# A change to a kernel

A Trainium2 kernel in Tile. Each change is traced through the code before it is run; then its result is given, and at the end why.

## The inputs

From the reference program:

~~~python
D_MODEL = 1024
BATCH = 1
SEQ = 512
DEPTH = 2
CHUNK = 64
Q_BLOCK = 128
N_MIXERS = 2
MEM_LEN = 256
MEM_WIDTH = D_MODEL // 4
MEM_HEADS = 4
MEM_HEAD_DIM = MEM_WIDTH // MEM_HEADS
TOKEN_WIDTH = D_MODEL - MEM_WIDTH
MIX_WIDTH = TOKEN_WIDTH + MEM_WIDTH
DIFF_HEAD_DIM = 64
DIFF_HEADS = TOKEN_WIDTH // (2 * DIFF_HEAD_DIM)
DIFF_PROJ = 3 * TOKEN_WIDTH + MEM_WIDTH
GLA_HEADS = 4
GLA_V_DIM = TOKEN_WIDTH // GLA_HEADS
GLA_K_DIM = GLA_V_DIM // 2
GLA_GATE_RANK = 16
GLA_GATE_TAU = 16.0
GLA_PROJ = 2 * GLA_HEADS * GLA_K_DIM + 2 * TOKEN_WIDTH + GLA_GATE_RANK + MEM_WIDTH
REL_BUCKETS = 32
REL_MAX_DIST = 128
D_FF = ((8 * D_MODEL // 3 + 127) // 128) * 128
CONV_WIDTH = 3
EPS = 1e-6
N_DIFF_LAYERS = (DEPTH + N_MIXERS - 1) // N_MIXERS
N_GLA_LAYERS = DEPTH // N_MIXERS
kernel_name = 'hybrid_diffattn_gla_memxattn_convffn'
_drawn_inputs = setup_inputs
def setup_inputs(seed: int = 0) -> dict:
    key = jax.random.key(seed)
    ks = jax.random.split(key, 21)
    f32 = jnp.float32
    def nrm(k, shape, scale):
        return jax.random.normal(k, shape, f32) * scale
    def gain(k, shape):
        return 1.0 + 0.05 * jax.random.normal(k, shape, f32)
    return {
        'x': nrm(ks[0], (BATCH, SEQ, D_MODEL), 1.0),
        'mem': nrm(ks[1], (BATCH, MEM_LEN, D_MODEL), 1.0),
        'rel_bias': nrm(ks[2], (REL_BUCKETS, DIFF_HEADS), 0.5),
        'attn_norm': gain(ks[3], (DEPTH, D_MODEL)),
        'ffn_norm': gain(ks[4], (DEPTH, D_MODEL)),
        'mem_norm': gain(ks[5], (DEPTH, D_MODEL)),
        'w_in_diff': nrm(ks[6], (N_DIFF_LAYERS, D_MODEL, DIFF_PROJ), D_MODEL ** -0.5),
        'diff_qk_norm': gain(ks[7], (N_DIFF_LAYERS, 2, DIFF_HEAD_DIM)),
        'diff_lambda': nrm(ks[8], (N_DIFF_LAYERS, 4, DIFF_HEAD_DIM), 0.1),
        'diff_out_norm': gain(ks[9], (N_DIFF_LAYERS, 2 * DIFF_HEAD_DIM)),
        'w_in_gla': nrm(ks[10], (N_GLA_LAYERS, D_MODEL, GLA_PROJ), D_MODEL ** -0.5),
        'gla_gate_w': nrm(ks[11], (N_GLA_LAYERS, GLA_GATE_RANK, GLA_HEADS * GLA_K_DIM), GLA_GATE_RANK ** -0.5),
        'gla_gate_b': nrm(ks[12], (N_GLA_LAYERS, GLA_HEADS * GLA_K_DIM), 0.1),
        'gla_out_norm': gain(ks[13], (N_GLA_LAYERS, GLA_V_DIM)),
        'w_mem_kv': nrm(ks[14], (DEPTH, D_MODEL, 2 * MEM_WIDTH), D_MODEL ** -0.5),
        'mem_qk_norm': gain(ks[15], (DEPTH, 2, MEM_HEAD_DIM)),
        'w_out': nrm(ks[16], (DEPTH, MIX_WIDTH, D_MODEL), MIX_WIDTH ** -0.5),
        'w_up': nrm(ks[17], (DEPTH, D_MODEL, 2 * D_FF), D_MODEL ** -0.5),
        'conv_w': nrm(ks[18], (DEPTH, CONV_WIDTH, 2 * D_FF), CONV_WIDTH ** -0.5),
        'conv_b': nrm(ks[19], (DEPTH, 2 * D_FF), 0.02),
        'w_down': nrm(ks[20], (DEPTH, D_FF, D_MODEL), D_FF ** -0.5),
    }
def setup_inputs(seed=0):
    import zlib
    import numpy as np
    out = dict(_drawn_inputs(seed))
    spreads = {}
    factors = {'mem_norm': 8.0,
     'gla_gate_b': 3.493,
     'gla_out_norm': 12.316,
     'mem_qk_norm': 8.0,
     'conv_b': 2.956}
    for name, (base, spread) in spreads.items():
        noise = np.random.default_rng([zlib.crc32(name.encode()), seed]).standard_normal(out[name].shape)
        drawn = base * np.exp(spread * noise) if base else spread * noise
        out[name] = __import__('jax').numpy.asarray(drawn.astype(out[name].dtype))
    for name, factor in factors.items():
        out[name] = (out[name] * factor).astype(out[name].dtype)
    return out
~~~

## The kernel

This version passes the check below. Parts that the changes do not touch are left out, as marked.

~~~python
import math
from bisect import bisect
from collections import deque
from contextlib import ExitStack
from itertools import cycle
import concourse.bass as bass
import concourse.tile as tile
from concourse import mybir
from concourse._compat import with_exitstack
F32 = mybir.dt.float32
F32R = mybir.dt.float32r
I32 = mybir.dt.int32
AF = mybir.ActivationFunctionType
ALU = mybir.AluOpType
AX = mybir.AxisListType
PSUM = bass.MemoryType.PSUM
DRAM = bass.MemoryType.DRAM
D = 1024
S = 512
KT = D // 128
NB = S // 128
MEM = 256
DFF = 2816
NJ = 2 * DFF // 128
EPS = 1e-6
LAM_INIT = 0.8 - 0.6 * math.exp(-0.3 * 0)
WTILE = 1024
HALVES = (6, 5)
XS = 36
WB = 6
TOGETHER = (((0, 2), (0, 0)), ((0, 3),), ((0, 1), (1, 1)), ((1, 2), (1, 0)), ((1, 3),))
NT = 3 * len(TOGETHER)
VNAMES = ('v0', 'v0', 'v2')
SCRIPT = """
# ... lines 35 to 41 left out
    L7 M8 3.5 T6 F0 3.64 b0
    V5 T7 8.42 V6 s1 N5 N4 F1
    L9 V7 P4 b2 4.45 T8 T9 s2 3.0
    L10 V8 3.55 X P5 q0
    L11 b3 V9 T10 4.2
    L12 F2 V10 s3 T11 3.8 q1 k0
    L13 3.15 l0 V11 T12 3.65
    L14 F3 t0 3.3 V12 T13 t1 l1 3.9 T14 l2 t2 2.3 O k1 t3 s4 l3 v0 t4 V13 V14 t6 t5 1.3 t7 F4 v1 s5 F5 6.15 ! 4.55
"""
ORDER = (('v', 0), ('qk', 1), ('kv', 0), ('qk', 2), ('vm', 2), ('kv', 1))
GLA = ("""
# ... lines 53 to 71 left out
PASS = ([[(0, (0, 1, 2)), (1, (0, 1, 2)), (2, (0, 1, 2)), (3, (0, 1, 2))],
# ... lines 73 to 75 left out
def _pieces():
    plan = []
    def piece(key, name, i, ks, *ranges):
        plan.append((key, name, i, ks, ranges))
    for l in range(2):
# ... lines 81 to 95 left out
        else:
            w = "w_in_gla"
            piece(("gm", 1), w, 0, K8, (2304, 2576))
            for c in range(5):
                piece(("g", c), w, 0, K8, (512 * c, min(512 * c + 512, 2304)))
        for i, part in enumerate(PASS[l]):
            for c, ks in part:
                piece(("o", l, i, c), "w_out", l, ks, (256 * c, 256 * c + 256))
        base = 0
        for nq in HALVES:
            for q in range(base, base + nq):
                piece(("ua", l, q), "w_up", l, K8, (256 * q, 256 * q + 256))
                piece(("ug", l, q), "w_up", l, K8, (DFF + 256 * q, DFF + 256 * q + 256))
            for c in range(4):
                piece(("dn", l, base, c), "w_down", l, tuple(range(2 * base, 2 * base + 2 * nq)),
                      (256 * c, 256 * c + 256))
            base += nq
    return plan
def _blocks():
    out = []
    for key, name, i, ks, ranges in _pieces():
        w = sum(b - a for a, b in ranges)
        step = WTILE // w
        out.append([(name, i, ks[j:j + step], ranges, w) for j in range(0, len(ks), step)])
    return out
class Filler:
    def __init__(self):
        self.q = deque()
        self.credit = 0.0
    def add(self, cost, fn):
        self.q.append((cost, fn))
    def mark(self, name):
        self.q.append((0.0, name))
    def _pop(self):
        cost, fn = self.q.popleft()
        if isinstance(fn, str):
            return fn
        fn()
        self.credit -= cost
        return None
    def fill(self, us):
        self.credit = min(self.credit, 0.0) + us
        while self.q and (self.credit > 0 or isinstance(self.q[0][1], str)):
            self._pop()
    def need(self, name):
        if any(fn == name for _, fn in self.q):
            credit = self.credit
            while self._pop() != name:
                pass
            self.credit = credit
    def flush(self):
        while self.q:
            self._pop()
        self.credit = 0.0
@with_exitstack
def trunk(ctx, tc, head_d, x_t, mem_t, wpack, cols_a_d, cols_d, conv_d, gate_d, rel_bias, diff_lambda, consts, onehot, out):
    nc = tc.nc
    mm = nc.tensor.matmul
    V, A, G = nc.vector, nc.scalar, nc.gpsimd
    perm = ctx.enter_context(tc.tile_pool(name="perm", bufs=1))
    xs = ctx.enter_context(tc.tile_pool(name="xs", bufs=1))
    wp = ctx.enter_context(tc.tile_pool(name="wp", bufs=2))
    cp = ctx.enter_context(tc.tile_pool(name="cp", bufs=4))
    ps = ctx.enter_context(tc.tile_pool(name="ps", bufs=2, space=PSUM))
    dr = ctx.enter_context(tc.tile_pool(name="dr", bufs=1, space=DRAM))
    ctx.enter_context(tc.manual_schedule(engines={mybir.EngineType.PE}))
    def bank(tag):
        return ps.tile([128, 512], F32, name=f"ps_{tag}", tag=tag)
    def xtile():
        return xs.tile([128, S], F32, name="xt", tag="xs", bufs=XS)
    def split_tiles(pool=None, tag="xs", bufs=XS):
        pool = pool or xs
        return (pool.tile([128, S], F32R, name=tag + "h", tag=tag, bufs=bufs),
                pool.tile([128, S], F32R, name=tag + "l", tag=tag, bufs=bufs))
    def small(name, bufs=None):
        return cp.tile([128, 16], F32, name=name, tag=name, bufs=bufs)
    def blk(b, w=128):
        return slice(w * b, w * b + w)
    C = perm.tile([128, 536], F32, name="C")[:, :512]
    ident = C[:, 0:128]
    MP, MF = C[:, 128:256].bitcast(I32), C[:, 256:384].bitcast(I32)
    eps = perm.tile([128, 1], F32, name="eps")
    V.memset(eps, EPS)
    def transpose(dst, src):
        n = src.shape[0]
        nc.tensor.transpose(dst, src, ident[:n, :n])
    def tables(name):
        tc.keep_in_program_order(A.preload_act_table_set(name))
    def newton(v, y, t):
        V.tensor_mul(t, y, y)
        V.scalar_tensor_tensor(t, t, -0.5, v, op0=ALU.mult, op1=ALU.mult)
        V.scalar_tensor_tensor(y, t, 1.5, y, op0=ALU.add, op1=ALU.mult)
# ... lines 188 to 190 left out
        V.tensor_scalar(v, src, inv, EPS, op0=ALU.mult, op1=ALU.add)
# ... lines 192 to 203 left out
    plan, blocks, made = _pieces(), _blocks(), []
    at = [0]
    def split_weights(c, raw, hi, lo, pin=False):
        ins = A.copy(hi[:, c], raw[:, c])
        if pin:
            tc.keep_in_program_order(ins)
        V.tensor_sub(lo[:, c], raw[:, c], hi[:, c].bitcast(F32))
    def raw_tile():
        return wp.tile([128, WTILE], F32, name="raw", tag="raw", bufs=3)
    def load_raw(raw, n):
        nc.sync.dma_start(raw[:, :n], wpack[at[0], :, :n])
        at[0] += 1
        return raw
    order = [(i, len(b[2]), b[4]) for i, piece in enumerate(blocks) for b in piece]
    first_of = [sum(len(q) for q in blocks[:i]) for i in range(len(blocks) + 1)]
    done, raw_q = [0], deque()
    def ahead():
        while len(raw_q) < 3 and done[0] + len(raw_q) < len(order):
            _, n, w = order[done[0] + len(raw_q)]
            raw_q.append(load_raw(raw_tile(), n * w))
    def make_block(raws=None):
        i, n, w = order[done[0]]
        if raws is None:
            ahead()
            raw = raw_q.popleft()
        else:
            raw = raws.pop(0)
        done[0] += 1
        while len(made) <= i:
            made.append([])
        hi, lo = (wp.tile([128, WTILE], F32R, name=t, tag=t, bufs=WB) for t in ("whi", "wlo"))
        split_weights(slice(0, n * w), raw, hi, lo, i == 2)
        made[i] += [(hi[:, blk(j, w)], lo[:, blk(j, w)]) for j in range(n)]
        if raws is None:
            ahead()
    used = [0]
    def weights(key, by_block=False):
        i = used[0]
        assert plan[i][0] == key, (plan[i][0], key)
        limit = first_of[i] + WB if by_block else first_of[min(i + 2, len(plan))]
        while done[0] < min(max(limit, first_of[i + 1]), len(order)):
            make_block()
        used[0] += 1
        parts, made[i] = made[i], None
        return parts
    def freed(i, k):
        if k in [sum(len(b[2]) for b in blocks[i][:j + 1]) - 1 for j in range(len(blocks[i]))] and done[0] < len(order):
            make_block()
    def split(hi, lo, src, gain):
        A.activation(hi, src, AF.Copy, scale=gain)
        V.scalar_tensor_tensor(lo, src, gain, hi.bitcast(F32), op0=ALU.mult, op1=ALU.subtract)
    F = Filler()
    def gemm(sh, sl, nb, key, w, evac, hook=None, late=False, spare=False):
        got, open_ = [], {}
        piece = [q[0] for q in plan].index(key)
        def unit(b, k0, k1):
            if not got:
                got.extend(weights(key, True))
            if k0 == 0:
                open_[b] = bank("tp" if spare and b == 0 else "lg" if late and b > 1 else "mm")[:, :w]
            p = open_[b]
            for k in range(k0, k1):
# ... lines 266 to 278 left out
        for b, k in units:
            F.add(6 * w / 2370.0, lambda b=b, k=k: unit(b, k, k + 2))
    def product(p, parts, n, pairs, ids=None):
        ids = range(len(parts)) if ids is None else ids
        first, last = (ids[0], ids[-1]) if len(ids) == len(parts) else (0, len(parts) - 1)
        for i in ids:
            (hi, lo), (bh, bl) = parts[i], pairs[i]
            mm(p, hi[:, blk(n)], bh, start=i == first, stop=False)
            mm(p, hi[:, blk(n)], bl, start=False, stop=False)
            mm(p, lo[:, blk(n)], bh, start=False, stop=i == last)
    xT = [None] * KT
    xh, xl = [None] * KT, [None] * KT
    xres = dr.tile([KT, 128, S], F32, name="xres")
    bias_d = dr.tile([6, 640], F32, name="bias_d")
    cols_a = perm.tile([128, 32], F32, name="cols_a")
    cols = perm.tile([128, 26], F32, name="cols")
    cv = [perm.tile([128, 4, NJ], F32, name=f"cv{l}") for l in range(2)]
    nlam = perm.tile([128, 1], F32, name="nlam")
    kmT = [None, perm.tile([128, 2, MEM], F32, name="kmT1")]
    vm = [None, perm.tile([128, 2, MEM], F32, name="vm1")]
    r_x = perm.tile([128, 3, 4], F32, name="r_x")
    r_mem = perm.tile([128, 2], F32, name="r_mem")
    def col(i, t=cols):
        return t[:, i:i + 1]
    c_attn = lambda l, k: col(8 * l + k, cols_a)
    c_mem = lambda l, k: col(16 + 8 * l + k, cols_a)
    c_ffn = lambda l, k: col(8 * l + k)
# ... lines 306 to 310 left out
    def group_norm(pool, y, nb, ng, d, on_dve=False, pin=False):
        ss = small("ss")
        for b in range(0, nb, 2):
            sq = xtile()[:, :2 * ng * d]
            A.activation(sq, y[:, b:b + 2].rearrange("p b n -> p (b n)"), AF.Square)
            ins = V.reduce_sum(ss[:, b * ng:(b + 2) * ng], sq.rearrange("p (g d) -> p g d", d=d), axis=AX.X)
            if pin and b == 0:
                tc.keep_in_program_order(ins)
        r = rsqrt(ss[:, :nb * ng], nb * ng, 1.0 / d, on_dve)
        yv = y.rearrange("p b (g d) -> p (b g) d", d=d)
        V.tensor_mul(yv, yv, r.unsqueeze(2).to_broadcast([128, nb * ng, d]))
    def bias_parts(rb, rs):
        V.tensor_copy(rs[:64, :6], rb)
        V.tensor_sub(rs[32:64, :6], rb[32:64], rs[32:64, :6].bitcast(F32))
    def bias_rows(rs, oh):
        out = []
        for tag, c in (("lg", slice(0, 512)), ("tp", slice(512, 640))):
            p = bank(tag)[:, :c.stop - c.start]
            mm(p, rs, oh[:, c], start=True, stop=True)
            out.append(p[:6])
        return out
    def lam(lv, lp):
        l2 = small("l2", 1)[:, :2]
        lv4 = lv.rearrange("p (a c b) -> p a c b", a=2, c=2)
        V.tensor_mul(lp, lv4[:, :, 0], lv4[:, :, 1])
        V.reduce_sum(l2, lp, axis=AX.X)
        A.activation(l2, l2, AF.Exp)
        V.scalar_tensor_tensor(nlam, l2[:, 1:2], -LAM_INIT, l2[:, 0:1], op0=ALU.add, op1=ALU.subtract)
    tables("natural_log_exp_and_others")
    memT = [xtile() for _ in range(4)]
    first = [bank("mm"), bank("mm"), bank("sm"), bank("sm")]
    def squares(src, acc):
        sq = xtile()
        A.activation(sq, src, AF.Square)
        if acc[0] is not None:
            V.tensor_add(sq, sq, acc[0])
        acc[0] = sq
    def token_rsqrt(tag, sq, nb, y, on_dve=False):
        p, ss = bank(tag), small("ss")[:, :nb]
        for b in range(nb):
            transpose(p[:, blk(b)], sq[:, blk(b)])
        V.reduce_sum(ss, p[:, :128 * nb].rearrange("p (b n) -> p b n", b=nb), axis=AX.X)
        return rsqrt(ss, nb, 1.0 / D, on_dve, y=y)
    def small_vectors():
        for c in (c_dq, c_mq(0), c_mq(1)):
            V.tensor_scalar_mul(c, c, 0.125)
        V.tensor_scalar_mul(c_do, c_do, 1.0 - LAM_INIT)
        for t in range(3):
            V.tensor_scalar_mul(c_go(t), c_go(t), 0.5)
        lam(lv, xtile()[:, 0:128].rearrange("p (a b) -> p a b", a=2))
    E = mybir.EngineType
    load = nc.sync.dma_start
    with tc.tile_pool(name="ini", bufs=1) as ip, tc.manual_schedule(engines={E.Activation, E.DVE, E.Pool, E.SP}):
        rb = ip.tile([64, 6], F32, name="rb")
        rs = ip.tile([128, 128], F32R, name="rs")
        oh_raw = ip.tile([64, 640], F32, name="oh_raw")
        oh = ip.tile([128, 640], F32R, name="oh")
# ... lines 368 to 374 left out
        raws = [ip.tile([128, WTILE], F32, name=f"raw{i}") for i in range(4)]
        for t in (blk(0, S // 2), blk(1, S // 2)):
            A.dma_start(raws[0][:, t], wpack[0, :, t])
        head = ip.tile([128, 32 + S], F32, name="head")
        for c in (slice(0, 32 + S // 2), slice(32 + S // 2, 32 + S)):
            load(head[:, c], head_d[:, c])
        xT[0] = head[:, 32:]
# ... lines 382 to 386 left out
        at[0] = 4
# ... lines 388 to 395 left out
        parts, acc, split_w = [], [None], [None]
        made.append(parts)
        done[0] = 4
        def operands(k):
            if k % 2 == 0:
                split_w[0] = [wp.tile([128, WTILE], F32R, name=n, tag=n, bufs=WB) for n in ("whi", "wlo")]
# ... lines 402 to 453 left out
    def mem_squares():
        for i in range(4):
            squares(memT[i], mem_acc)
        sq = mem_acc[0]
        V.tensor_add(sq[:, 0:256], sq[:, 0:256], sq[:, 256:512])
    def mem_kv(l):
        hs, ls = [None] * KT, [None] * KT
        km = [None]
        def operands(ks=range(KT)):
            if l == 0 and km[0] is None:
                mem_squares()
            if km[0] is None:
                km[0] = xtile().rearrange("p (b n) -> p b n", b=2)
            for k in ks:
                if k % 2 == 0:
                    mh, ml = split_tiles()
                c = blk(k % 2, 256)
                hs[k], ls[k] = mh[:, c], ml[:, c]
                split(hs[k], ls[k], memT[k // 2][:, c], c_mem(l, k))
        def ev(b, p):
            A.activation(km[0][:, b], p[:, :256], AF.Copy, scale=r_mem[:, b:b + 1])
            A.activation(vm[l][:, b], p[:, 256:], AF.Copy, scale=r_mem[:, b:b + 1])
        def keys(tag="lg"):
            F.need(f"kv{l}")
            p = bank(tag)
            for hp in range(2):
                for b in range(2):
                    transpose(p[:, 256 * hp + 128 * b:256 * hp + 128 * b + 128], km[0][:, b, blk(hp)])
            A.activation(kmT[l].rearrange("p a b -> p (a b)"), p, AF.Copy, scale=c_mk(l))
# ... lines 483 to 487 left out
    class MemAttn:
        def __init__(self, pool, l, qm, mix, on_dve):
            self.pool, self.l, self.qm, self.mix, self.on_dve = pool, l, qm, mix, on_dve
            self.live = {}
        def norm(self):
            group_norm(self.pool, self.qm, NB, 4, 64, self.on_dve, self.l == 1)
        def queries(self):
            self.qT = [xtile() for _ in range(2)]
            for hp in range(2):
                p = bank("tp")
                for b in range(NB):
                    transpose(p[:, blk(b)], self.qm[:, b, blk(hp)])
                A.activation(self.qT[hp], p, AF.Copy, scale=c_mq(self.l))
        def logits(self, *blocks):
            banks = [(bank(tag), bank(tag)) for _, tag in zip(blocks, ("lg", "sm") if self.l else ("lg", "tp"))]
            for b, pl in zip(blocks, banks):
                for hp in range(2):
                    for j in range(2):
                        hh = blk(j, 64)
                        mm(pl[j][:, blk(hp, 256)], self.qT[hp][hh, blk(b)], kmT[self.l][hh, hp], start=True, stop=True)
            for b, pl in zip(blocks, banks):
                self.softmax(b, pl)
        def softmax(self, b, pl):
            sm, rc = small("smm")[:, :4], small("rcm")[:, :4]
            for j in range(2):
# ... lines 513 to 522 left out
                self.live[2 * b + j] = pe
        def turn(self, u, tag="tp"):
            pe = self.live[u]
            pt = bank(tag)
            for t in range(4):
                transpose(pt[:, blk(t)], pe[:, blk(t)])
            pT = xtile()
            (V.tensor_copy if self.l or u % 2 == 0 else A.copy)(pT, pt)
            self.live[u] = pT
        def values(self, pair, tag="sm"):
            if pair == 0:
                self.out = [split_tiles() if self.l else split_tiles(self.pool, "mx", 4) for _ in range(2)]
# ... lines 535 to 547 left out
    def do(script, doing):
        for what in script.split():
            if what[0].isdigit():
                F.fill(float(what))
            else:
                doing[what[0]](int(what[1:] or 0))
    def diff_layer(pool, mix, acc):
        r = r_x[:, 0]
        qm = pool.tile([128, NB, MEM], F32, name="qm", bufs=1)
        kmT[0] = pool.tile([128, 2, MEM], F32, name="kmT0", bufs=1)
        vm[0] = pool.tile([128, 2, MEM], F32, name="vm0", bufs=1)
        vm1 = pool.tile([128, NB, 256], F32, name="v0", bufs=1)
        vv = pool.tile([128, NB, 512], F32, name="vv", bufs=1)
        vs = [vv[:, :, 0:256], vv[:, :, 256:512], vm1]
        qk = {}
        def halves(d0, d1):
            def ev(b, p):
                A.activation(d0[:, b], p[:, :256], AF.Copy, scale=r[:, b:b + 1])
                A.activation(d1[:, b], p[:, 256:], AF.Copy, scale=r[:, b:b + 1])
            return ev
        def project_qk(pr):
            qk[pr] = (pool.tile([128, NB, 256], F32, name="qs", bufs=1),
                      pool.tile([128, NB, 256], F32, name="ks", bufs=1))
            gemm(xh, xl, NB, ("qk", pr), 512, halves(*qk[pr]))
            F.mark(f"qk{pr}")
        heads, pairs, scales = {}, {}, {}
        def norms(pr, i):
            F.need(f"qk{pr}")
            group_norm(pool, qk[pr][i], NB, 4, 64)
        def prepare(h):
            pr, j = divmod(h, 2)
            t2 = []
            for src, g, nm in zip(qk[pr], (c_dq, c_dk), ("qT", "kT")):
                dst = pool.tile([128, S], F32, name=nm, bufs=3)
# ... lines 582 to 589 left out
        live = {}
        def members(t):
            pr, s = divmod(t, len(TOGETHER))
            out, at = [], 0
            for j, i in TOGETHER[s]:
                out.append((2 * pr + j, i, 4 * j + i, at))
                at += 128 * (i + 1)
            return pr, out, at
        def bias(h):
            bt = heads[h]["bt"] = pool.tile([128, S], F32, name="bt", bufs=2)
            src = bass.AP(tensor=bias_d.tensor, offset=bias_d[h].offset + 1, ap=[[1, 128], [1, 512]])
            nc.sync.dma_start(bt, src)
            G.memset(bt[0:64, 0:64], -1e30)
        def logits(t, tag="lg"):
            pr, group, _ = members(t)
            P = pairs[pr]
# ... lines 606 to 638 left out
        def turn(t):
            _, _, n = members(t)
            pt = bank("tp")
            for c in range(0, n, 128):
                transpose(pt[:, c:c + 128], live[t][:, c:c + 128])
            wT = xtile()
            A.copy(wT[:, :n], pt[:, :n])
            live[t] = wT
        def values(t):
            pr, group, _ = members(t)
            wT = live.pop(t)
            for h, i, _, at in group:
                H = heads[h]
# ... lines 652 to 660 left out
        def output(h, s0):
# ... lines 662 to 668 left out
            def scale():
                close()
                V.tensor_mul(rs, rs, y)
                o = heads[h]["o"] = pool.tile([128, NB, 128], F32, name="o", bufs=2)
                V.tensor_mul(o, po.rearrange("p (b d) -> p b d", d=128),
                                     rs.unsqueeze(2).to_broadcast([128, NB, 128]))
            scales[h] = scale
        def finish(h):
            p = bank("tp")
            for b in range(NB):
                transpose(p[:, blk(b)], heads[h]["o"][:, b])
            mh, ml = split_tiles()
            split(mh, ml, p, c_do)
            mix[h] = (mh, ml)
        qk[0] = (pool.tile([128, NB, 256], F32, name="qs", bufs=1),
                 pool.tile([128, NB, 256], F32, name="ks", bufs=1))
# ... lines 685 to 690 left out
        ops, keys = [None] * 2, [None] * 2
# ... lines 692 to 704 left out
        last = []
# ... lines 706 to 716 left out
    def gla_layer(pool, mix, acc):
        r = r_x[:, 2]
        qm = pool.tile([128, NB, MEM], F32, name="qm", bufs=1)
        q = pool.tile([128, NB, 384], F32, name="q", bufs=1)
        k = pool.tile([128, NB, 384], F32, name="k", bufs=1)
        v = pool.tile([128, NB, 768], F32, name="gv", bufs=1)
        rr = pool.tile([128, NB, 768], F32, name="rr", bufs=1)
# ... lines 724 to 728 left out
        def scales():
            token_rsqrt("sm", acc[0], NB, r_x[:, 2], True)
            V.tensor_scalar_mul(rq[:, :NB], r, 96.0 ** -0.5)
            V.tensor_scalar_mul(rh[:, :NB], r, 0.5)
        def copy(dst, src, b, sc=r):
            A.activation(dst, src, AF.Copy, scale=sc[:, b:b + 1])
        def ev_gl(b, p):
            copy(gl[:, b, :16], p[:, :16], b)
            copy(qm[:, b], p[:, 16:], b)
        def ev_r(b, p, off, w):
            th = xtile()[:, :w]
            d = rr[:, b, off:off + w]
            A.activation(th, p, AF.Tanh, scale=rh[:, b:b + 1])
            copy(d, p, b)
            V.scalar_tensor_tensor(d, th, 1.0, d, op0=ALU.add, op1=ALU.mult)
        def ev0(b, p):
            copy(q[:, b], p[:, :384], b, rq)
            copy(k[:, b, :128], p[:, 384:], b)
        def ev1(b, p):
            copy(k[:, b, 128:], p[:, :256], b)
            copy(v[:, b, :256], p[:, 256:], b)
# ... lines 750 to 763 left out
        gw = gate_raw[0]
        A.copy(gw3, gw)
        V.tensor_sub(gw3[64:96], gw[64:96], gw3[64:96].bitcast(F32))
        def turn_gate(i):
            p = bank("tp")
            for b in range(NB):
                transpose(p[:, blk(b)], gl[:, b])
            A.copy(gl3[0:16], p[:16])
            A.copy(gl3[64:80], p[:16])
            V.tensor_sub(gl3[32:48], p[:16], gl3[0:16].bitcast(F32))
# ... lines 774 to 777 left out
        def decay_sums(h):
            pz = bank(("lg", "sm")[h % 2])
            mm(pz[:96], gw3[:, blk(h, 96)], gl3, start=True, stop=True)
            t, la = xtile()[:96], xtile()[:96]
            A.activation(t, pz[:96], AF.Abs)
            A.activation(t, t, AF.Exp, scale=-1.0)
            A.activation(t, t, AF.Ln, bias=1.0)
            V.scalar_tensor_tensor(la, pz[:96], 0.0, t, op0=ALU.min, op1=ALU.subtract)
            sums[h] = pool.tile([96, S], F32, name=f"gs{h}", bufs=1)
            V.tensor_tensor_scan(sums[h], keep, la, 0.0, op0=ALU.mult, op1=ALU.add)
# ... lines 788 to 795 left out
        sv = s.rearrange("p (b n) -> p b n", b=NB)
# ... lines 797 to 811 left out
        def products(h):
# ... lines 813 to 819 left out
            x = qx[h] = pool.tile([96, NB, 192], F32, name="qx", bufs=2)
# ... lines 821 to 827 left out
        def scores(h):
            pp = bank("lg")
            for b in range(NB):
                mm(pp[:, blk(b)], ke[:, blk(b)], qi[:, blk(b)], start=True, stop=True)
            V.copy_predicated(sv, MF.unsqueeze(1).to_broadcast([128, NB, 128]),
                              pp.rearrange("p (b n) -> p b n", b=NB))
        def past_scores(h, b2):
            pp = bank("lg")
            for b in (2 * b2, 2 * b2 + 1):
                mm(pp[:, blk(b % 2, 192)], ki[:, blk(b)], qx[h][:, b], start=True, stop=True)
            pv = pp[:, :384].rearrange("p (b c n) -> p b c n", b=2, c=3)
            V.copy_predicated(
                sv[:, 2 * b2:2 * b2 + 2].rearrange("p b (c n) -> p b c n", c=2),
                MP.rearrange("p (c n) -> p c n", c=2).unsqueeze(1).to_broadcast([128, 2, 2, 64]), pv[:, :, 0:3:2])
            A.copy(sv[0:64, 2 * b2:2 * b2 + 2, 64:128], pv[0:64, :, 1])
        def turn_keys(h):
            pt = bank("tp")
            for b in range(3):
                transpose(pt[:, blk(b, 96)], ed[:, blk(b)])
            kd[h] = pool.tile([128, 3, 96], F32, name="kd", bufs=1)
            A.copy(kd[h].rearrange("p b d -> p (b d)"), pt[:, :288])
        state = {}
        def states(h, b2):
# ... lines 851 to 856 left out
            for b in bs:
                sl = p[:96, blk(b % 2, 192)]
                sn = pool.tile([96, 192], F32, name="st", bufs=4)
# ... lines 860 to 864 left out
        def outputs(h, b2):
            hv = blk(h, 192)
            if b2 == 0:
                o_[h] = pool.tile([128, NB, 192], F32, name="go", bufs=2)
            po = bank("sm")
            for b in (2 * b2, 2 * b2 + 1):
                oc = blk(b % 2, 192)
                mm(po[:, oc], s[:, blk(b)], v[:, b, hv], start=True, stop=b == 0)
                if b:
                    mm(po[:, oc], qx[h][:, b, 0:128], state[b - 1], start=False, stop=True)
            A.copy(o_[h][:, 2 * b2:2 * b2 + 2].rearrange("p b d -> p (b d)"), po[:, :384])
        rn = {}
        def norm(h):
            ss = small("ss")[:, :NB]
            for b in range(0, NB, 2):
                sq = xtile()[:, :384]
                A.activation(sq, o_[h][:, b:b + 2].rearrange("p b n -> p (b n)"), AF.Square)
                V.reduce_sum(ss[:, b:b + 2], sq.rearrange("p (g d) -> p g d", d=192), axis=AX.X)
            rn[h] = rsqrt(ss, NB, 1.0 / 192, True, y=small("rs0")[:, :NB])
        def gate(h):
            F.need(f"r{h // 2}")
            for b in range(NB):
                hv = rr[:, b, blk(h, 192)]
                V.scalar_tensor_tensor(hv, o_[h][:, b], rn[h][:, b:b + 1], hv, op0=ALU.mult, op1=ALU.mult)
        def finish(t):
            p = bank("tp")
            for b in range(NB):
                transpose(p[:, blk(b)], rr[:, b, blk(t)])
            mh, ml = split_tiles()
            split(mh, ml, p, c_go(t % 3))
            mix[t] = (mh, ml)
# ... lines 896 to 902 left out
    def load_x(src):
        for k in range(KT):
            xT[k] = xtile()
            nc.sync.dma_start(xT[k], src[k])
    def update(n, p, gain, acc):
        V.tensor_add(xT[n], xT[n], p)
        if gain is None:
            return
        xh[n], xl[n] = split_tiles()
        split(xh[n], xl[n], xT[n], gain(n))
        squares(xT[n], acc)
    def out_proj(l, mix, part, acc, late=None):
        got, kk = {}, dict(PASS[l][part])
        turns = cycle(("mm", "mm", "sm", "sm") if late is not None else ("mm", "sm") if acc else ("mm",))
        def unit(n, i):
            c, ks = n // 2, kk[n // 2]
            if i == 0:
                if c not in got:
                    got[c] = weights(("o", l, part, c))
                got["p", n] = bank(next(turns))
            p = got["p", n]
            product(p, got[c], n % 2, [mix[k] for k in ks], (i,))
            if i == len(ks) - 1:
                update(n, p, None if acc is None else (lambda k: c_ffn(l, k)), acc)
        def give(units):
            for u in units:
                F.add(0.65, lambda u=u: unit(*u))
        units = [(2 * c + n, i) for c, ks in PASS[l][part] for n in range(2) for i in range(len(ks))]
        if late is None:
            return give(units)
        early = [u for u in units if u[0] < 4 and kk[u[0] // 2][u[1]] != late]
        if l == 0:
            early.sort(key=lambda u: u[1] >= 2)
        give([u for u in early if u[0] < 3])
        return lambda: give([u for u in early if u[0] == 3] + [u for u in units if u not in early])
    gate_raw = [None]
    def ffn(pool, l, acc):
        rB = pool.tile([128, S], F32, name="rB", bufs=1)
        us = [pool.tile([128, S + 128], F32, name=f"u{i}", bufs=1)[:, :S + 2] for i in range(4)]
        for u in us:
            G.memset(u[:, 0:2], 0.0)
        nu = [0]
        def up(parts, n):
            i = nu[0]
            nu[0] += 1
            p = bank("mm" if i % 4 < 2 else "sm")
            product(p, parts, n, list(zip(xh, xl)))
            return p, us[i % 4]
        def conv(p, u, j):
            V.tensor_mul(u[:, 2:], p, rB)
            c = pool.tile([128, S], F32, name="cvo", bufs=6)
            A.activation(c, u[:, 2:], AF.Identity, scale=cv[l][:, 2, j:j + 1], bias=cv[l][:, 3, j:j + 1])
            V.scalar_tensor_tensor(c, u[:, 1:S + 1], cv[l][:, 1, j:j + 1], c, op0=ALU.mult, op1=ALU.add)
            V.scalar_tensor_tensor(c, u[:, 0:S], cv[l][:, 0, j:j + 1], c, op0=ALU.mult, op1=ALU.add)
            return c
        def row_scales(sq):
            p = bank("tp")
            (one, _), (hi, lo) = split_tiles(), split_tiles()
            G.memset(one[:, :128].bitcast(F32), 1.0)
            A.copy(hi, sq)
            V.tensor_sub(lo, sq, hi.bitcast(F32))
            mm(p, one[:, :128], hi, start=True, stop=False)
            mm(p, one[:, :128], lo, start=False, stop=True)
            v, t = xtile(), xtile()
            A.activation(rB, p, AF.Ln, scale=1.0 / D, bias=eps)
            V.tensor_scalar(v, p, 1.0 / D, EPS, op0=ALU.mult, op1=ALU.add)
            A.activation(rB, rB, AF.Exp, scale=-0.5)
            newton(v, rB, t)
        base = 0
        for half, nq in enumerate(HALVES):
            mids = []
            for q in range(base, base + nq):
                wa = weights(("ua", l, q))
                wg = None
                for n in range(2):
                    ua = up(wa, n)
                    wg = wg or weights(("ug", l, q))
                    ug = up(wg, n)
                    if q == 0 and n == 0:
                        row_scales(acc[0])
                    ca = conv(*ua, 2 * q + n)
                    cg = conv(*ug, 22 + 2 * q + n)
                    A.activation(cg, cg, AF.Silu)
                    V.tensor_mul(ca, ca, cg)
                    mh, ml = split_tiles() if len(mids) < 5 else split_tiles(pool, "mid", 18)
                    A.copy(mh, ca)
                    V.tensor_sub(ml, ca, mh.bitcast(F32))
                    mids.append((mh, ml))
            last = half == 1
            if last and l == 0:
                tables("natural_log_exp_and_others")
            acc2 = [None]
            for c in range(4):
                if last and l == 0 and c == 0:
                    gw = gate_raw[0] = pool.tile([128, S], F32, name="cvo", bufs=6)[:96, :384]
                    G.memset(gw, 0.0)
                    for b in range(3):
                        load(gw[32 * b:32 * b + 17], gate_d)
                pn = bank("lg"), bank("tp")
                parts = weights(("dn", l, base, c))
                final = last and l == 1 and c == 3
                for n in range(2):
                    cut = len(parts) - 2 if final and n else len(parts)
                    product(pn[n], parts[:cut], n, mids)
                for n in range(2):
                    if final and n == 1:
                        V.tensor_add(xT[7], xT[7], pn[n])
                        for t, tag, queue in ((blk(0, S // 2), "mm", nc.sync), (blk(1, S // 2), "sm", nc.scalar)):
                            p = bank(tag)[:, :S // 2]
                            product(p, parts[cut:], n, [(bh[:, t], bl[:, t]) for bh, bl in mids[cut:]])
                            V.tensor_add(xT[7][:, t], xT[7][:, t], p)
                            queue.dma_start(out[7, :, t], xT[7][:, t])
                        continue
                    update(2 * c + n, pn[n], (lambda k: c_attn(1, k)) if last and l == 0 else None, acc2)
                    if last and l == 0:
                        nc.sync.dma_start(xres[2 * c + n], xT[2 * c + n])
                    if last and l == 1:
                        nc.sync.dma_start(out[2 * c + n], xT[2 * c + n])
            base += nq
        return acc2
    acc = None
    for l in range(2):
        with tc.tile_pool(name=f"at{l}", bufs=2) as pool:
            mix = [None] * 8
            sums, acc = acc, [None]
            if l == 0:
                diff_layer(pool, mix, acc)
            else:
                gla_layer(pool, mix, sums)
                out_proj(1, mix, len(PASS[1]) - 1, acc)
                F.flush()
        with tc.tile_pool(name=f"ff{l}", bufs=2) as pool:
# ... lines 1035 to 1038 left out
    same = (i[:, None] // 64) == (i[None, :] // 64)
# ... lines 1040 to 1050 left out
def kernel(**inputs):
# ... lines 1052 to 1059 left out
    def wide(a, n):
        return a.reshape(n, 128).T
    blocks = [b for piece in _blocks() for b in piece]
# ... lines 1063 to 1068 left out
    two = lambda a: np.concatenate([a, a], axis=-1).reshape(-1, 128).T
# ... lines 1070 to 1087 left out
    for name, a in layouts.items():
        a = np.ascontiguousarray(a)
        arrays[f"in_{name}_dram"] = a
        args.append(nc.dram_tensor(f"in_{name}_dram", a.shape, mybir.dt.from_np(a.dtype),
                                   kind="ExternalInput").ap())
    args.append(nc.dram_tensor("out_0_dram", (KT, 128, S), F32, kind="ExternalOutput").ap())
# ... lines 1094 to 1098 left out
~~~

## The check

Each version is built for the chip and then run in the instruction-level simulator with its race detector on. The run must end, and the outputs must be finite and agree with the reference within bounds. A version can fail by a data race, a semaphore race, a deadlock, NaN or inf, wrong values, a read of memory that it has not written, or a refusal by the build. The simulator fills memory that was never written with NaN and refuses most reads of bytes that still belong to an earlier tile. Tile gives a tile its slot at its first write; tiles of one tag take their slots in the order in which the code first writes them, while other ready work may be reordered; a deadlock over slots is found when the kernel is built.

## Change 1, to the kernel above

~~~diff
--- before.py
+++ after.py
@@ -25,7 +25,7 @@
 EPS = 1e-6
 LAM_INIT = 0.8 - 0.6 * math.exp(-0.3 * 0)
 WTILE = 1024
-HALVES = (6, 5)
+HALVES = (4, 4, 3)
 XS = 36
 WB = 6
 TOGETHER = (((0, 2), (0, 0)), ((0, 3),), ((0, 1), (1, 1)), ((1, 2), (1, 0)), ((1, 3),))
@@ -118,6 +118,7 @@
         step = WTILE // w
         out.append([(name, i, ks[j:j + step], ranges, w) for j in range(0, len(ks), step)])
     return out
+TURNS = ('mm', 'mm', 'sm', 'sm', 'lg', 'lg', 'tp', 'tp')
 class Filler:
     def __init__(self):
         self.q = deque()
@@ -221,6 +222,32 @@
         while len(raw_q) < 3 and done[0] + len(raw_q) < len(order):
             _, n, w = order[done[0] + len(raw_q)]
             raw_q.append(load_raw(raw_tile(), n * w))
+    def combined(raw, n):
+        pairs = n // 2
+        full = lambda t: t[:, :512 * pairs].rearrange("p (j i c) -> p j i c", j=pairs, i=4)
+        (h0, l0), (h1, l1) = [tuple(wp.tile([128, WTILE], F32R, name=t, tag=t, bufs=WB) for t in ("whi", "wlo"))
+                              for _ in range(2)]
+        r, wsum = full(raw), sum_pool[0].tile([128, WTILE], F32, name="wsum", bufs=2)
+        a12, a22, a11, a21 = (r[:, :, i] for i in range(4))
+        sv = wsum[:, :512 * pairs].rearrange("p (i j c) -> p i j c", i=4, j=pairs)
+        s1, s2, s3, s4 = (sv[:, i] for i in range(4))
+        ADD.tensor_add(s1, a21, a22)
+        ADD.tensor_sub(s3, a11, a21)
+        ADD.tensor_sub(s2, s1, a11)
+        ADD.tensor_sub(s4, a12, s2)
+        A.copy(full(h0)[:, :, :3], r[:, :, :3])
+        V.tensor_sub(full(l0)[:, :, :3], r[:, :, :3], full(h0)[:, :, :3].bitcast(F32))
+        m = slice(0, 512 * pairs)
+        A.copy(h1[:, m], wsum[:, m])
+        V.tensor_sub(l1[:, m], wsum[:, m], h1[:, m].bitcast(F32))
+        out = []
+        for j in range(pairs):
+            own = lambda t, i: t[:, 512 * j + 128 * i:512 * j + 128 * i + 128]
+            new = lambda t, i: t[:, 128 * (pairs * i + j):128 * (pairs * i + j) + 128]
+            out.append([(own(h0, 2), own(l0, 2)), (own(h0, 0), own(l0, 0)), (new(h1, 3), new(l1, 3)),
+                        (own(h0, 1), own(l0, 1)), (new(h1, 0), new(l1, 0)), (new(h1, 1), new(l1, 1)),
+                        (new(h1, 2), new(l1, 2))])
+        return out
     def make_block(raws=None):
         i, n, w = order[done[0]]
         if raws is None:
@@ -231,16 +258,22 @@
         done[0] += 1
         while len(made) <= i:
             made.append([])
-        hi, lo = (wp.tile([128, WTILE], F32R, name=t, tag=t, bufs=WB) for t in ("whi", "wlo"))
-        split_weights(slice(0, n * w), raw, hi, lo, i == 2)
-        made[i] += [(hi[:, blk(j, w)], lo[:, blk(j, w)]) for j in range(n)]
+        if plan[i][0][0] == "dn":
+            made[i] += combined(raw, n)
+        else:
+            hi, lo = (wp.tile([128, WTILE], F32R, name=t, tag=t, bufs=WB) for t in ("whi", "wlo"))
+            split_weights(slice(0, n * w), raw, hi, lo, i == 2)
+            made[i] += [(hi[:, blk(j, w)], lo[:, blk(j, w)]) for j in range(n)]
         if raws is None:
             ahead()
-    used = [0]
+    used, sum_pool = [0], [None]
+    ADD = G
     def weights(key, by_block=False):
         i = used[0]
         assert plan[i][0] == key, (plan[i][0], key)
         limit = first_of[i] + WB if by_block else first_of[min(i + 2, len(plan))]
+        if i + 1 < len(plan) and plan[i + 1][0][0] == "dn":
+            limit = first_of[i + 1] + 1
         while done[0] < min(max(limit, first_of[i + 1]), len(order)):
             make_block()
         used[0] += 1
@@ -938,22 +971,26 @@
     gate_raw = [None]
     def ffn(pool, l, acc):
         rB = pool.tile([128, S], F32, name="rB", bufs=1)
-        us = [pool.tile([128, S + 128], F32, name=f"u{i}", bufs=1)[:, :S + 2] for i in range(4)]
-        for u in us:
-            G.memset(u[:, 0:2], 0.0)
-        nu = [0]
-        def up(parts, n):
+        sum_pool[0] = pool
+        old = list(zip(xh, xl))
+        nu, taken = [0], [0]
+        def ctile():
+            return pool.tile([128, S], F32, name="cvo", bufs=8)
+        def up(parts, n, ops):
             i = nu[0]
             nu[0] += 1
-            p = bank("mm" if i % 4 < 2 else "sm")
-            product(p, parts, n, list(zip(xh, xl)))
-            return p, us[i % 4]
-        def conv(p, u, j):
-            V.tensor_mul(u[:, 2:], p, rB)
-            c = pool.tile([128, S], F32, name="cvo", bufs=6)
-            A.activation(c, u[:, 2:], AF.Identity, scale=cv[l][:, 2, j:j + 1], bias=cv[l][:, 3, j:j + 1])
-            V.scalar_tensor_tensor(c, u[:, 1:S + 1], cv[l][:, 1, j:j + 1], c, op0=ALU.mult, op1=ALU.add)
-            V.scalar_tensor_tensor(c, u[:, 0:S], cv[l][:, 0, j:j + 1], c, op0=ALU.mult, op1=ALU.add)
+            p = bank(TURNS[i % 8])
+            product(p, parts, n, ops)
+            return p
+        def conv(p, j, scaled):
+            if not scaled:
+                u = ctile()
+                V.tensor_mul(u, p, rB)
+                p = u
+            c = ctile()
+            A.activation(c, p, AF.Identity, scale=cv[l][:, 2, j:j + 1], bias=cv[l][:, 3, j:j + 1])
+            V.scalar_tensor_tensor(c[:, 1:], p[:, :S - 1], cv[l][:, 1, j:j + 1], c[:, 1:], op0=ALU.mult, op1=ALU.add)
+            V.scalar_tensor_tensor(c[:, 2:], p[:, :S - 2], cv[l][:, 0, j:j + 1], c[:, 2:], op0=ALU.mult, op1=ALU.add)
             return c
         def row_scales(sq):
             p = bank("tp")
@@ -968,56 +1005,157 @@
             V.tensor_scalar(v, p, 1.0 / D, EPS, op0=ALU.mult, op1=ALU.add)
             A.activation(rB, rB, AF.Exp, scale=-0.5)
             newton(v, rB, t)
-        base = 0
-        for half, nq in enumerate(HALVES):
+        def scaled_tokens():
+            out = []
+            for k in range(KT):
+                t = ctile()
+                V.scalar_tensor_tensor(t, xT[k], c_ffn(l, k), rB, op0=ALU.mult, op1=ALU.mult)
+                hi, lo = split_tiles()
+                A.copy(hi, t)
+                V.tensor_sub(lo, t, hi.bitcast(F32))
+                out.append((hi, lo))
+            return out
+        def mid_tile():
+            taken[0] += 1
+            pool_, tag, bufs = (pool, "mid", 18) if taken[0] <= 18 else (xs, "xs", XS)
+            return pool_.tile([128, S], F32R, name="mid", tag=tag, bufs=bufs)
+        def parts_of(t, hi, lo):
+            A.copy(hi, t)
+            V.tensor_sub(lo, t, hi.bitcast(F32))
+        left, right = blk(0, 256), blk(1, 256)
+        def combine(b2, b1):
+            t12, t34 = ctile(), ctile()
+            ADD.tensor_sub(t12[:, left], b1[:, right], b1[:, left])
+            ADD.tensor_sub(t12[:, right], b2[:, right], t12[:, left])
+            ADD.tensor_sub(t34[:, left], b2[:, right], b1[:, right])
+            ADD.tensor_sub(t34[:, right], b2[:, left], t12[:, right])
+            h, lo, m = (mid_tile(), mid_tile()), (mid_tile(), mid_tile()), mid_tile()
+            parts_of(b1[:, left], m[:, left], m[:, right])
+            for t, hi, lw in zip((t12, t34), h, lo):
+                parts_of(t, hi, lw)
+            two = lambda hi, lw, c: (hi[:, c], lw[:, c])
+            return lambda bh, bl: [
+                (m[:, left], m[:, right]), two(bh, bl, left), two(bh, bl, right), two(h[1], lo[1], right),
+                two(h[0], lo[0], left), two(h[0], lo[0], right), two(h[1], lo[1], left)]
+        def down(base, nq, mids, tags, last, acc2):
+            first = used[0]
+            sizes = [2 if plan[i][0][0] == "dn" else 1 for i, _, _ in order]
+            live = sum(sizes[first_of[first]:done[0]])
+            emitted = [0] * 4
+            banks = {}
+            two = 2 if nq == 4 else 1
+            seq = [(0, m) for m in range(nq - 1)] + [(1, m) for m in range(two)] + [(0, nq - 1)]
+            seq += [(1, m) for m in range(two, nq)] + [(c, m) for c in (2, 3) for m in range(nq)]
+            def refill():
+                nonlocal live
+                while done[0] < len(order) and live + sizes[done[0]] <= WB and done[0] < first_of[min(used[0] + 2, len(plan))]:
+                    live += sizes[done[0]]
+                    make_block()
+            def start(c):
+                assert plan[used[0]][0] == ("dn", l, base, c)
+                used[0] += 1
+                ta, tb = (("mm", "sm"), ("lg", "tp"))[(c + tags) % 2]
+                banks[c] = [bank(t) for t in (ta, ta, tb, tb)]
+            ends = last and l == 1
+            place = [(2, left), (0, left), (0, right), (1, left), (1, right), (2, right), (3, left)]
+            steps = (0, 5, 6, 3, 4, 1, 2)
+            def multiply(c, m, i):
+                final = ends and c == 3
+                b, h = (3, right) if final and i == 1 else place[i]
+                close = {5: 2, 6: 3, 4: 1, 2: 0} if not final else {5: 2, 1: 3, 4: 1, 2: 0}
+                (hi, lo), (bh, bl) = made[first + c][m][i], mids[m][i]
+                for t, (w, v) in enumerate(((hi, bh), (hi, bl), (lo, bh))):
+                    mm(banks[c][b][:, h], w, v, start=b not in seen[c], stop=m == nq - 1 and t == 2 and i in close)
+                    seen[c].add(b)
+            def decode(c):
+                n1, n2, b = 2 * c, 2 * c + 1, banks[c]
+                u = ctile()
+                x1, x2 = xT[n1], xT[n2]
+                A.copy(u[:, left], b[2][:, left])
+                V.tensor_add(x1[:, left], x1[:, left], b[2][:, left])
+                V.tensor_add(u[:, left], u[:, left], b[2][:, right])
+                V.tensor_add(u[:, right], u[:, left], b[1][:, right])
+                V.tensor_add(u[:, left], u[:, left], b[3][:, left])
+                V.tensor_add(x1[:, right], x1[:, right], u[:, right])
+                x2v = x2.rearrange("p (h c) -> p h c", h=2)
+                V.tensor_add(x2v, x2v, u[:, left].unsqueeze(1).to_broadcast([128, 2, 256]))
+                return x1, x2, b
+            def finish_tile(n):
+                if last and l == 0:
+                    xh[n], xl[n] = split_tiles()
+                    split(xh[n], xl[n], xT[n], c_attn(1, n))
+                    squares(xT[n], acc2)
+                    nc.sync.dma_start(xres[n], xT[n])
+                if last and l == 1:
+                    nc.sync.dma_start(out[n], xT[n])
+            seen = [set() for _ in range(4)]
+            refill()
+            for c, m in seq:
+                if c not in banks:
+                    start(c)
+                    refill()
+                piece = first + c
+                size = len(blocks[piece][m // 2][2]) // 2
+                if ends and c == 3:
+                    for i in (0, 5, 6, 1, 3, 4, 2) if m == 0 else ():
+                        for t in range(nq):
+                            multiply(c, t, i)
+                else:
+                    for i in steps:
+                        multiply(c, m, i)
+                if m == nq - 1:
+                    made[piece] = None
+                if m == 2 * (m // 2) + size - 1:
+                    live -= 2
+                    refill()
+                if m < nq - 1:
+                    continue
+                x1, x2, b = decode(c)
+                V.tensor_add(x2, x2, b[1])
+                finish_tile(2 * c + 1)
+                if ends and c == 3:
+                    for h, p, queue in ((left, b[3][:, right], nc.sync), (right, b[0][:, right], nc.scalar)):
+                        V.tensor_add(x1[:, h], x1[:, h], p)
+                        queue.dma_start(out[2 * c, :, h], x1[:, h])
+                else:
+                    V.tensor_add(x1, x1, b[0])
+                    finish_tile(2 * c)
+        base, tokens, acc2 = 0, old, None
+        for part, nq in enumerate(HALVES):
             mids = []
+            taken[0] = 0
+            nu[0] = 0
             for q in range(base, base + nq):
+                if q == 2:
+                    tokens = fresh
                 wa = weights(("ua", l, q))
-                wg = None
+                wg, c2 = None, []
                 for n in range(2):
-                    ua = up(wa, n)
+                    ua = up(wa, n, tokens)
                     wg = wg or weights(("ug", l, q))
-                    ug = up(wg, n)
+                    ug = up(wg, n, tokens)
                     if q == 0 and n == 0:
                         row_scales(acc[0])
-                    ca = conv(*ua, 2 * q + n)
-                    cg = conv(*ug, 22 + 2 * q + n)
+                    ca = conv(ua, 2 * q + n, q > 1)
+                    cg = conv(ug, 22 + 2 * q + n, q > 1)
                     A.activation(cg, cg, AF.Silu)
                     V.tensor_mul(ca, ca, cg)
-                    mh, ml = split_tiles() if len(mids) < 5 else split_tiles(pool, "mid", 18)
-                    A.copy(mh, ca)
-                    V.tensor_sub(ml, ca, mh.bitcast(F32))
-                    mids.append((mh, ml))
-            last = half == 1
+                    c2.append(ca)
+                    if n == 0:
+                        bh, bl = mid_tile(), mid_tile()
+                        parts_of(ca, bh, bl)
+                mids.append(combine(*c2)(bh, bl))
+                if q == 0:
+                    fresh = scaled_tokens()
+            last = part == len(HALVES) - 1
+            acc2 = [None]
             if last and l == 0:
                 tables("natural_log_exp_and_others")
-            acc2 = [None]
-            for c in range(4):
-                if last and l == 0 and c == 0:
-                    gw = gate_raw[0] = pool.tile([128, S], F32, name="cvo", bufs=6)[:96, :384]
-                    G.memset(gw, 0.0)
-                    for b in range(3):
-                        load(gw[32 * b:32 * b + 17], gate_d)
-                pn = bank("lg"), bank("tp")
-                parts = weights(("dn", l, base, c))
-                final = last and l == 1 and c == 3
-                for n in range(2):
-                    cut = len(parts) - 2 if final and n else len(parts)
-                    product(pn[n], parts[:cut], n, mids)
-                for n in range(2):
-                    if final and n == 1:
-                        V.tensor_add(xT[7], xT[7], pn[n])
-                        for t, tag, queue in ((blk(0, S // 2), "mm", nc.sync), (blk(1, S // 2), "sm", nc.scalar)):
-                            p = bank(tag)[:, :S // 2]
-                            product(p, parts[cut:], n, [(bh[:, t], bl[:, t]) for bh, bl in mids[cut:]])
-                            V.tensor_add(xT[7][:, t], xT[7][:, t], p)
-                            queue.dma_start(out[7, :, t], xT[7][:, t])
-                        continue
-                    update(2 * c + n, pn[n], (lambda k: c_attn(1, k)) if last and l == 0 else None, acc2)
-                    if last and l == 0:
-                        nc.sync.dma_start(xres[2 * c + n], xT[2 * c + n])
-                    if last and l == 1:
-                        nc.sync.dma_start(out[2 * c + n], xT[2 * c + n])
+                gw = gate_raw[0] = ctile()[:96, :384]
+                G.memset(gw, 0.0)
+                for b in range(3):
+                    load(gw[32 * b:32 * b + 17], gate_d)
+            down(base, nq, mids, nu[0] // 4 % 2, last, acc2)
             base += nq
         return acc2
     acc = None
~~~

### Trace

1. The hunks in order.
 - `HALVES` becomes `(4, 4, 3)`, which recuts the `dn` pieces; `TURNS` names eight bank turns.
 - `combined` makes seven weight parts per k pair from `raw`: two `whi`/`wlo` pairs and one `wsum` tile, with sums on GpSimd.
 - `make_block` sends `dn` blocks there; `weights` gets a smaller limit before a `dn` piece.
 - In `ffn`, the `us` tiles go, `cvo` has 8 slots and `conv` works on shifted column ranges.
 - `scaled_tokens` makes 16 new `xs` tiles, and `mid_tile`/`combine` make seven mid tiles per pair.
 - `down` multiplies into four banks per `c`, decodes on ScalarE and VectorE, and refills weights.
 - `gw` is now taken before `down`.

2. Weight layout. A `dn` block has w=256 and step 4: nq=4 gives 4+4 ks, nq=3 gives 4+2, so `pairs` is 2, 2 or 2, 1. In `raw`, group i=0..3 is (k0,n1), (k0,n2), (k1,n1), (k1,n2), read as `a12, a22, a11, a21`. So k1 is inner index 1 and k0 is 2. `combine(*c2)` takes `b2, b1`, and `c2[0]` is n=0, that is k0. The two sides agree. `wsum` is (i j c) and `new` reads 128*(pairs*i+j), the same place. `h0` group 3 is never written, and `own` reads only 0, 1, 2.

3. Is the algebra right? S1=A21+A22, S3=A11-A21, S2=S1-A11, S4=A12-S2. T1=B12-B11, T2=B22-T1, T3=B22-B12, and the last is B21-T2, the usual T4 negated. The lists pair A11·B11, A12·B21, S4·B22, A22·(-T4), S1·T1, S2·T2, S3·T3. `place` puts them at b2 left, b0 left, b0 right, b1 left, b1 right, b2 right, b3 left. `decode` forms U2=P1+P6, U4=U2+P5, U3=U2+P7. x1 gets P1+P2 and U4+P3; x2 gets U3+P4 and U3+P5. These are the four Winograd results with the sign of P4 absorbed.

4. Two column groups share a bank: does the second start clear the first? `start=b not in seen[c]` gives the flag only to the bank's first matmul. The Trainium skill's PSUM page says that flag clears the written bits of the whole 2 KiB bank, and a later unflagged matmul onto clear bits overwrites. Thus i=5 overwrites the right of b2 and leaves the left accumulating. In steps 0,5,6,3,4,1,2 the last writer of b2 is 5, of b3 6, of b1 4, of b0 2, matching `close`.

5. The final order 0,5,6,1,3,4,2 sends i=1 to b3 right, so `close` has 1:3, and b0 holds only its right half. The last adds read b3 right and b0 right only; `decode` reads neither half of b0. For ordinary c, b3 right is unwritten and unread. At m=0 of c=3 every `made` entry for t=0..2 is needed: the refills after (2,1) and (2,2) see live 4 and then 2, enough for both blocks of c3. They exist.

6. Weight slots, nq=4. The last `ug` call makes one `dn` block: ua 2 + ug 2 + 2 = 6 = WB. In `down`, live starts at 2; refill adds c0b1 and c1b0, reaching 6. After (0,1) live is 4 and c1b1 is made; after (1,1) c2b0; after (0,3) c2b1. Steps (1,2), (1,3) find c1b1. For nq=3, c1b1 comes after (0,1), c2b0 after (0,2), c2b1 after (1,1). Each allocation waits only for matmuls emitted earlier on the in-order PE. Refilled ua/ug blocks count 1 each and add to the same 6.

7. Can `xs` lock up? During q=0 there are at most 8 xT and 16 old halves, leaving 12 of 36, apart from transient tiles. `fresh` wants 16, so k=6 and 7 may wait for the old halves, whose last readers are q=1 matmuls. Does q=1 need anything behind them? Its mids are numbers 8 to 14, in the 18-slot tag. Its `cvo` tiles come after t6 and t7, which may stay held, leaving 6 slots. Its four ups go to lg, lg, tp, tp and can finish even before q=1's own evacuation. The old halves then free and q=2 proceeds. Later xs use is 8+16+10=34 (28 mids less 18). The next part's mids wait for a `down` already ahead on PE.

8. `cvo` with `gw` held: conv and combine need about ca0, ca1, t12, t34 plus passing tiles. `gw` takes a slot only before the last `down` of layer 0, where each `decode` needs one more. Seven serve. `gw` is later read in `gla_layer`; its copy to `gw3` waits on no PE result of that layer, so tiles laid over its bytes only wait. Lines 724 to 728 are left out and their exact placement is not claimed.

9. PSUM rotation. nq=4 has 16 ups, the last four in lg, lg, tp, tp; `tags`=0 starts c=0 on mm, sm. nq=3 has 12 ups ending on mm, sm; `tags`=1 starts on lg, tp. c=1 takes the other four; c=2 follows c=0's `decode`, which is emitted after (0,nq-1). No bank needs a later matmul to free it.

10. Convolution edges. `c[:, 1:]` adds `p[:, :S-1]` and `c[:, 2:]` adds `p[:, :S-2]`, equal to the old two zero columns. For q>1, p is PSUM; VectorE has one PSUM input there, the other is c in SBUF. q=0 and 1 multiply by `rB`; from q=2 the tokens already hold gain and `rB`. `rB` is written in q=0, before conv and `scaled_tokens`, and xT is read before `down` changes it.

11. GpSimd operands. All `ADD` inputs and outputs are `raw`, `wsum` or `cvo` in SBUF, so its lack of a PSUM port is not met. `sum_pool[0]` is set at the head of `ffn`, and no `dn` block is made outside it.

12. Space in bytes. Printed perm 8064, xs 73728, wp 61440, small tiles about 3072, and ff 2048+16384+36864+8192=63488: 209792 of about 212992. Left-out perm lines could add some. The ff pool was 61440, so growth is 2048. The at1 tiles printed already reach 65664 over the same base, so ff is not the peak.

13. Names: `fresh` is set at q=0 and read at q=2; `seen`, `place` and `steps` are set before the loop. `start` asserts the plan key, and `used` advances c=0..3 in order, since `seq` first meets them so.

14. Weighing: no fault was followed to a failure. The riskiest new access is the unflagged first matmul into a bank's right half, closed by `start=b not in seen[c]`; next is the wait of `fresh` for the old tokens, closed by mids 8 to 14 lying in the `mid` tag. Unseen space and how the builder views shared-bank groups remain the doubt. A pass is expected.

Verdict before the run: it passes the check (chance of passing: 77 in 100).

### Result

The version passed the check. It also gave the right result on a Trainium2 chip.

## Why change 1 passed

A near version deadlocked:

~~~text
DeadlockException: Deadlock detected!
Tile whi_3563 (needed by I-3572, InstTensorCopy from kernel.py::238) is waiting for a slot of tag 'whi' (without tag= or offset=, a tile's tag is its name) of pool 'wp' (bufs=6); all of that tag's slots are held by whi_3405, whi_3407, whi_3420, whi_3422, whi_3481, whi_3483.
Tile ps_sm_3519 (needed by I-3521, InstMatmult from kernel.py::1066) is waiting for a slot of tag 'sm' of pool 'ps' (bufs=2); all of that tag's slots are held by ps_sm_3435, ps_sm_3436.
[cut]
~~~

From that version to this one (the hunks that bear on the fault; 4 others are left out):

~~~diff
--- before.py
+++ after.py
@@ -1055,15 +1055,17 @@
                 assert plan[used[0]][0] == ("dn", l, base, c)
                 used[0] += 1
-                ta, tb = tags if c % 2 else tags[::-1]
+                ta, tb = (("mm", "sm"), ("lg", "tp"))[(c + tags) % 2]
                 banks[c] = [bank(t) for t in (ta, ta, tb, tb)]
-            def region(c, i):
-                b, h = ((2, left), (0, left), (0, right), (1, left), (1, right), (2, right), (3, left))[i]
-                return banks[c][b], h, b
-            def multiply(c, m, i, seen, end):
-                p, h, b = region(c, i)
+            ends = last and l == 1
+            place = [(2, left), (0, left), (0, right), (1, left), (1, right), (2, right), (3, left)]
+            steps = (0, 5, 6, 3, 4, 1, 2)
+            def multiply(c, m, i):
+                final = ends and c == 3
+                b, h = (3, right) if final and i == 1 else place[i]
+                close = {5: 2, 6: 3, 4: 1, 2: 0} if not final else {5: 2, 1: 3, 4: 1, 2: 0}
                 (hi, lo), (bh, bl) = made[first + c][m][i], mids[m][i]
-                for s_, (w, v) in enumerate(((hi, bh), (hi, bl), (lo, bh))):
-                    mm(p[:, h], w, v, start=b not in seen, stop=end and s_ == 2)
-                    seen.add(b)
+                for t, (w, v) in enumerate(((hi, bh), (hi, bl), (lo, bh))):
+                    mm(banks[c][b][:, h], w, v, start=b not in seen[c], stop=m == nq - 1 and t == 2 and i in close)
+                    seen[c].add(b)
             def decode(c):
                 n1, n2, b = 2 * c, 2 * c + 1, banks[c]
@@ -1155,5 +1156,5 @@
                 for b in range(3):
                     load(gw[32 * b:32 * b + 17], gate_d)
-            down(base, nq, mids, (("mm", "sm"), ("lg", "tp"))[nu[0] // 4 % 2], last, acc2)
+            down(base, nq, mids, nu[0] // 4 % 2, last, acc2)
             base += nq
         return acc2
~~~

The easiest place to break is the order of `seq`. For nq=4 it issues (0,0), (0,1), (0,2), then (1,0) and (1,1), and only then (0,3). So c=1 needs four PSUM banks while c=0 still holds its four, and c=0 gives them up only after its last products and `decode`. PE is scheduled in program order, so c=1 cannot wait for those banks.

The line that keeps it right is `ta, tb = (("mm", "sm"), ("lg", "tp"))[(c + tags) % 2]`: consecutive c take disjoint tag pairs. c=0 has mm, sm and c=1 has lg, tp; with nq=3 they swap. c=2 returns to c=0's pair after c=0's `decode` is issued.

The near version passed one pair, `("mm", "sm")` here, and `tags if c % 2 else tags[::-1]` only reversed it. Every c used the same two tags of two slots. The message shows this: ps_sm_3519 waits while ps_sm_3435 and ps_sm_3436 hold `sm`. Recounting ids fits c=1's first matmul, I-3521, behind c=0 (likely; the message does not name c). The wait of whi_3563 follows: c1's first weights stay held behind that matmul.

The rule on slots and order comes from the code and the message. Nothing of the near version reached a chip; the changed version was right there.

The trace in hindsight. Step 9 decided it: it gives c=1 "the other four" banks and places c=2 after c=0's `decode`, the exact point where the near version fails. Step 14 ranked the shared-bank start flag and `fresh` above it.

Step 5 is false in "The refills after (2,1) and (2,2) see live 4 and then 2": with nq=3, c3's first block is made after (1,2) and its second after (2,1), where live is 4; after (2,2) live is again 4 and no c3 block remains. Its conclusion that both exist holds.

Step 12's "about 3072" for small tiles is partly a guess from left-out lines, and step 8 leaves a placement open. The result settles the space, slot and shared-bank doubts.

To carry over. When matmuls of the next output group are issued before the last ones of the current group on an in-order PE, check that the two groups draw PSUM banks from disjoint tags, or from enough slots, until the first group's evacuation is issued.
